# A change to a kernel

A Trainium2 kernel in Tile. Each change is traced through the code before it is run; then its result is given, and at the end why.

## The inputs

From the reference program:

~~~python
D_MODEL = 1024
BATCH = 1
SEQ = 128
DEPTH = 2
DEC_BATCH = 1
DEC_SEQ = 512
PAST_LEN = 128
GRID_W = 64
N_AH_LAYERS = (DEPTH + 1) // 2
N_ML_LAYERS = DEPTH // 2
A_HEADS = 4
A_KV_HEADS = 2
A_GROUP = A_HEADS // A_KV_HEADS
A_HEAD_DIM = 128
A_Q = A_HEADS * A_HEAD_DIM
A_KV = A_KV_HEADS * A_HEAD_DIM
Q_BLOCK = 128
ROPE_THETA = 10000.0
HY_CH = D_MODEL // 2
HY_BANDS = 8
HY_EMB = 1 + 2 * HY_BANDS
HY_W = 64
HY_TARGET = 1e-2
HY_FAST_PCT = 0.3
HY_SLOW_PCT = 1.5
HY_MAX_DECAY = math.log(HY_TARGET) / HY_FAST_PCT
HY_MIN_DECAY = math.log(HY_TARGET) / HY_SLOW_PCT
AH_IN = A_Q + 2 * A_KV + 3 * HY_CH
AH_OUT = A_Q + HY_CH
ML_HEADS = 8
ML_HEAD_DIM = D_MODEL // ML_HEADS
ML_W = ML_HEADS * ML_HEAD_DIM
ML_IN = 4 * ML_W + 4 * ML_HEADS
ML_CHUNK = 64
D_FF = 2816
NORM_EPS = 1e-6
NEG_BIG = -1e30
kernel_name = 'hybrid_diffusion_step'
~~~

The reference program's inputs, by name, type and shape:

~~~text
x_prompt: float32 [1, 128, 1024]
x_sample: float32 [1, 512, 1024]
cache_attn_k: float32 [1, 1, 128, 2, 128]
cache_attn_v: float32 [1, 1, 128, 2, 128]
state_mlstm_C: float32 [1, 1, 2, 8, 128, 128]
state_mlstm_n: float32 [1, 1, 2, 8, 128]
state_mlstm_m: float32 [1, 1, 2, 8]
c: float32 [1, 1024]
c_ctx: float32 [1024]
w_mod: float32 [2, 1024, 6144]
b_mod: float32 [2, 6144]
norm_mix_pre: float32 [2, 1024]
norm_mix_post: float32 [2, 1024]
norm_ffn_pre: float32 [2, 1024]
norm_ffn_post: float32 [2, 1024]
ffn_w_up: float32 [2, 1024, 5632]
ffn_conv_w: float32 [2, 3, 5632]
ffn_conv_b: float32 [2, 5632]
ffn_w_down: float32 [2, 2816, 1024]
ah_w_in: float32 [1, 1024, 2560]
ah_w_out: float32 [1, 1024, 1024]
attn_q_norm: float32 [1, 128]
attn_k_norm: float32 [1, 128]
hy_conv_w: float32 [1, 3, 1536]
hy_conv_b: float32 [1, 1536]
hy_w1: float32 [1, 17, 64]
hy_b1: float32 [1, 64]
hy_w2: float32 [1, 64, 64]
hy_b2: float32 [1, 64]
hy_w3: float32 [1, 64, 1024]
hy_b3: float32 [1, 1024]
hy_sin_freq: float32 [1, 2, 64]
hy_skip: float32 [1, 512]
ml_w_in: float32 [1, 1024, 4128]
ml_b_gates: float32 [1, 32]
ml_conv_w: float32 [1, 3, 2048]
ml_conv_b: float32 [1, 2048]
ml_head_norm: float32 [1, 1024]
ml_w_out: float32 [1, 1024, 1024]
~~~

## The kernel

This version passes the check below. Parts that the changes do not touch are left out, as marked.

~~~python
import math
from contextlib import ExitStack
import numpy as np
import concourse.bass as bass
import concourse.tile as tile
from concourse import mybir
from concourse._compat import with_exitstack
F32 = mybir.dt.float32
FR = mybir.dt.float32r
I32 = mybir.dt.int32
BF = mybir.dt.bfloat16
AF = mybir.ActivationFunctionType
ALU = mybir.AluOpType
AX = mybir.AxisListType
P = 128
D = 1024
KT = D // P
LS, LP = 512, 128
T = LS + LP
NTT = T // P
FF = 2816
NJ = FF // P
CUT = 384
HALVES = ((0, 1, 2), (3, 4))
EPS = 1e-6
DH = 128
NH = 4
NMH = 8
HC = 512
HE = 17
HW = 64
NEG = -1e30
MAGIC = 12582912.0
RSQ = 0x5F3759DF
VEC = {}
_n = 0
for _name, _w in (
    ("g_mix0", 8), ("g_ffn0", 8), ("g_mix1", 8), ("g_ffn1", 8),
    ("fw0", 132), ("fb0", 44), ("fw1", 132), ("fb1", 44),
    ("hw", 36), ("hb", 12), ("hskip", 4),
    ("mw", 48), ("mb", 16), ("mnorm", 8), ("gb", 1), ("m0", 1),
    ("c", 16), ("hf0", 1), ("hb1", 1), ("hf1", 1), ("hb2", 1),
    ("idst", 40), ("comb", 4), ("bm0", 48), ("bm1", 48),
):
    VEC[_name] = (_n, _n + _w)
    _n += _w
NV = _n
def bc(ap, shape):
    return ap.broadcast_to(list(shape))
class Order:
    LAT = 125.0
    TICK = 10240.0 / 3
    WARM = 1275.0
    LEAD = 2500.0
    SPARE = 7000.0
    def __init__(self):
        self.t = dict.fromkeys(("PE", "DVE", "ACT", "POOL", "SP"), 0.0)
        self.wrote = {}
        self.last = {}
        self.sides = []
        self.ready = set()
        self.cap = {"mm": 3, "aux": 2}
        self.slots = {k: [0.0] * n for k, n in self.cap.items()}
        self.fin = 0.0
        self.ticks = {}
        self.after = None
        self.dma = 0.0
        self.idle = lambda: False
    @property
    def clock(self):
        return self.t["PE"]
    @staticmethod
    def blocks(ap):
        d = ap.ap
        pitch = d[0][0] or 1
        lo = hi = ap.offset % pitch if pitch > 1 else 0
        for st, n in d[1:]:
            if st > 0:
                hi += st * (n - 1)
            else:
                lo += st * (n - 1)
        return ap.name, range(lo // P, hi // P + 1)
    def avail(self, aps):
        t = 0.0
        for ap in aps:
            nm, bl = self.blocks(ap)
            w = self.wrote.get(nm)
            if w:
                t = max([t] + [w[q] for q in bl if q in w])
        return t
    def issue(self, eng, cost, outs, ins, lat=0.0, rows=1.0):
        t = max(self.t[eng], self.avail(ins) + self.LAT)
        for o in outs + [i for i in ins if str(i.space) == bass.MemoryType.PSUM]:
            x = self.last.get(o.name)
            if x is not None and x[1] != eng:
                t = max(t, x[0] + self.LAT)
        if eng == "PE":
            q = int(t // self.TICK)
            self.ticks[q] = self.ticks.get(q, 0.0) + cost * rows
            if self.ticks.get(q - 1, 0.0) < self.WARM:
                cost *= 2
        e = t + cost
        self.t[eng] = e
        f = e + lat
        for o in outs:
            nm, bl = self.blocks(o)
            w = self.wrote.setdefault(nm, {})
            for q in bl:
                w[q] = f
        for o in list(outs) + list(ins):
            x = self.last.get(o.name)
            if x is None or x[0] < f:
                self.last[o.name] = (f, eng)
        self.fin = max(self.fin, f)
    def side_after(self, *aps):
        self.after = self.avail(aps)
    def side_free(self, ap):
        self.after = self.last[ap.name][0]
    def spawn(self, gen, after=(), low=0.0, lead=None):
        self.sides.append([max(self.clock, self.avail(after)), gen, (), low, self.LEAD if lead is None else lead])
    def when(self, s):
        r = s[2]
        if s[3] and not r:
            return max(s[0], self.t["DVE"] - s[3], self.t["ACT"] - s[3])
        t = max(s[0], self.t["DVE"] - s[4], self.t["ACT"] - s[4])
        if isinstance(r, str):
            return max(t, min(self.slots[r])) if self.slots[r] else None
        return t if all(k in self.ready for k in r) else None
    def step(self, s):
        keep, self.fin = self.fin, 0.0
        s[2] = ()
        try:
            d = next(s[1])
        except StopIteration:
            self.sides = [x for x in self.sides if x is not s]
            self.fin = keep
            return
        s[0] = max(self.fin, s[0])
        if self.after is not None:
            s[0], self.after = max(self.clock, self.after), None
        if isinstance(d, (list, str)):
            s[2] = d
        elif d is not None:
            s[0] = self.clock + d
        self.fin = keep
    def pump(self):
        while True:
            for s in self.sides:
                w = self.when(s)
                if w is not None and w <= self.clock:
                    self.step(s)
                    break
            else:
                if max(self.t["DVE"], self.t["ACT"]) > self.clock + self.SPARE or not self.idle():
                    return
    def first(self):
        return min(((w, n) for n, w in enumerate(map(self.when, self.sides)) if w is not None), default=(None, 0))
    def advance(self):
        w, n = self.first()
        assert w is not None, [(x[1].__name__, x[2]) for x in self.sides]
        self.step(self.sides[n])
    def until(self, t):
        self.pump()
        while True:
            w, n = self.first()
            if w is None or w >= max(t, self.clock):
                return
            self.step(self.sides[n])
    def need(self, keys):
        for k in keys:
            while k not in self.ready:
                self.advance()
    def drain(self):
        while self.sides:
            self.advance()
    def take(self, kind):
        while not self.slots[kind]:
            self.advance()
        self.until(min(self.slots[kind]))
    def got(self, kind, ap):
        assert self.slots[kind], ap.name
        t = min(self.slots[kind])
        self.slots[kind].remove(t)
        self.last[ap.name] = (t, "")
    def gave(self, kind, ap):
        self.slots[kind].append(self.last[ap.name][0])
class Lane:
    def __init__(self, od, engine, key):
        self.od, self.engine, self.key = od, engine, key
    def cost(self, op, outs, ins):
        n = 1
        for d in max(outs + ins, key=lambda a: a.free_size()).shape[1:]:
            n *= d
        psum = any(str(a.space) == bass.MemoryType.PSUM for a in outs + ins)
        if self.key == "DVE":
            if op in ("tensor_scalar", "tensor_copy") and not psum:
                return 0.52 * n + 70 + (60 if len(ins) > 1 else 0)
            return 1.04 * n + (130 if psum else 70)
        if self.key == "ACT":
            return 0.833 * n + 95 + (145 if len(ins) > 1 else 0)
        if op == "tensor_tensor":
            return 2.3 * n + 25
        return 1.05 * n + 25
    def __getattr__(self, op):
        f = getattr(self.engine, op)
        def call(*args, **kw):
# ... lines 207 to 211 left out
            if op == "dma_start":
                t = self.od.t
                n = outs[0].nbytes()
                self.od.issue("SP", 70.0, [], [])
                self.od.dma = max(self.od.dma, self.od.t["SP"], self.od.avail(ins)) + n / 400.0
                f_ = self.od.dma + 2000.0
                for o in outs:
                    nm, bl = self.od.blocks(o)
                    w = self.od.wrote.setdefault(nm, {})
                    for q in bl:
                        w[q] = f_
                self.od.fin = max(self.od.fin, f_)
                return r
            self.od.issue(self.key, self.cost(op, outs, ins), outs, ins)
            return r
        self.__dict__[op] = call
        return call
class Task:
    def __init__(self, run, src=None, prep=None, hold=False, keys=()):
        self.run, self.src, self.prep, self.hold, self.keys = run, src, prep, hold, keys
        self.w = None
class Bunch:
    def __init__(self, nc, od):
        self.tensor = nc.tensor
        self.vector, self.scalar = Lane(od, nc.vector, "DVE"), Lane(od, nc.scalar, "ACT")
        self.gpsimd, self.sync = Lane(od, nc.gpsimd, "POOL"), Lane(od, nc.sync, "SP")
@with_exitstack
def hybrid_step(ctx: ExitStack, tc: tile.TileContext, A: dict, O: dict):
    od = Order()
    nc = Bunch(tc.nc, od)
    ctx.enter_context(tc.manual_schedule())
    cst = ctx.enter_context(tc.tile_pool(name="cst", bufs=1))
    wp = ctx.enter_context(tc.tile_pool(name="wp", bufs=3))
    rw = ctx.enter_context(tc.tile_pool(name="rw", bufs=3))
    mw = ctx.enter_context(tc.tile_pool(name="mw", bufs=2))
    rp = ctx.enter_context(tc.tile_pool(name="rp", bufs=11))
    pp = ctx.enter_context(tc.tile_pool(name="pp", bufs=44))
    sp = ctx.enter_context(tc.tile_pool(name="sp", bufs=24))
    mmp = ctx.enter_context(tc.tile_pool(name="mmp", bufs=3, space=bass.MemoryType.PSUM))
    auxp = ctx.enter_context(tc.tile_pool(name="auxp", bufs=2, space=bass.MemoryType.PSUM))
    def const(shape, name, src=None, dt=F32):
        t = cst.tile(shape, dt, tag=name, name=name)
        if src is not None:
            nc.sync.dma_start(t, src)
        return t
    def page(name, dt=F32):
        return pp.tile([P, 648], dt, tag="pg", name=name)
    def row(name, dt=F32):
        return rp.tile([P, D], dt, tag="row", name=name)
    def small(name, n, dt=F32):
        return sp.tile([P, 8], dt, tag="sm", name=name)[:, :n]
    def mm(name):
        t = mmp.tile([P, 1024], F32, tag="mm", name=name)
        od.got("mm", t)
        return t
    def aux(name):
        t = auxp.tile([P, 512], F32, tag="aux", name=name)
        od.got("aux", t)
        return t
    def MM(out, lhsT, rhs, start=True, stop=True):
        r = nc.tensor.matmul(out, lhsT, rhs, start=start, stop=stop)
        n = 1
        for d in rhs.shape[1:]:
            n *= d
        t = max(107.0, n / 2.4 + 2.5)
        t = t if rhs.dtype == FR else max(214.0, 4 * n / 2.4 + 5.0)
        od.issue("PE", t, [out], [lhsT, rhs], 100.0, lhsT.shape[0] / P)
    def TR(out, in_, idn=None):
        r = nc.tensor.transpose(out, in_, ident if idn is None else idn)
        od.issue("PE", 107.0, [out], [in_], 100.0)
    vec = const([P, NV], "vec", A["vec"])
    ident = const([P, P], "ident", A["ident"])
    ones = const([P, P], "ones")
    nc.vector.memset(ones, 1.0)
    onesr = const([P, P], "onesr", dt=FR)
    nc.scalar.copy(onesr, ones)
    def V(name, i=0, n=1, p0=0, p1=P):
        o = VEC[name][0]
        return vec[p0:p1, o + i : o + i + n]
    def split(h, l, src, eng=None, copy=nc.scalar.copy):
        copy(h, src)
        (eng or nc.vector).tensor_tensor(l, src, h.bitcast(F32), op=ALU.subtract)
    def rsqrt(ss, n, scale, name, eps=EPS):
        v, y, q, a = (small(name + c, n) for c in "vyqa")
        nc.vector.tensor_scalar(v, ss, scale, eps, op0=ALU.mult, op1=ALU.add)
        nc.vector.tensor_scalar(y.bitcast(I32), v.bitcast(I32), -0.5, RSQ, op0=ALU.mult, op1=ALU.add)
        nc.vector.scalar_tensor_tensor(q, v, -0.5, y, op0=ALU.mult, op1=ALU.mult)
        for n in range(3):
            nc.vector.tensor_tensor(a, q, y, op=ALU.mult)
            if n < 2:
                nc.vector.scalar_tensor_tensor(q, a, 1.5, q, op0=ALU.add, op1=ALU.mult)
            nc.vector.scalar_tensor_tensor(y, a, 1.5, y, op0=ALU.add, op1=ALU.mult)
        return y
    SPLIT3 = ((0, 0), (1, 0), (0, 1))
    def mm3(out, lhs, rhs, first=True, last=True):
        for q, (a, b) in enumerate(SPLIT3):
            MM(out, lhs[a], rhs[b], first and q == 0, last and q == 2)
    def fm_part(out, w, act, c0, c1):
        for k in range(KT):
            if k % 2 == 0:
                od.until(od.avail([x[:, k * P : (k + 2) * P] for x in w] + [x[:, c0:c1] for x in act[k] + act[k + 1]]))
            mm3(out, [x[:, k * P : (k + 1) * P] for x in w], [x[:, c0:c1] for x in act[k]], k == 0, k == KT - 1)
            if k % 2:
                yield
    def fm_task(src, act, name, evac, needs=()):
        def run(w):
            od.need(needs)
            od.take("mm")
            ps = mm(name)
            yield from fm_part(ps[:, P:512], w, act, 0, CUT)
            yield from fm_part(ps[:, 512 : 512 + T - CUT], w, act, CUT, T)
            evac([(ps[:, P : P + T], 0, T)])
            od.gave("mm", ps)
        return Task(run, src)
    def fm_head(specs, act, needs_a, needs_b):
# ... lines 327 to 329 left out
        def early(n):
            def run(w):
                od.need(needs_a)
                if n % 2 == 0:
                    od.take("mm")
                    st[n] = mm(specs[n][1])
                    left[n] = min(2, n_ - n)
                st[n, "w"] = w
                o = n % 2 * 512
                yield from fm_part(st[n - n % 2][:, o : o + CUT], w, act, 0, CUT)
            return Task(run, specs[n][0], hold=n >= n_ - 3)
        def late(n):
            def run(w):
                od.need(needs_b)
                od.take("aux")
                pl = aux(specs[n][1] + "l")
                held = w is None
                yield from fm_part(pl[:, 0 : T - CUT], st[n, "w"] if held else w, act, CUT, T)
                m, o = n - n % 2, n % 2 * 512
                specs[n][2]([(st[m][:, o : o + CUT], 0, CUT), (pl[:, 0 : T - CUT], CUT, T)])
                od.gave("aux", pl)
                left[m] -= 1
                if not left[m]:
                    od.gave("mm", st[m])
                if held:
                    release()
            return Task(run, None if n >= n_ - 3 else specs[n][0])
        back = list(range(max(0, n_ - 3), n_)) + list(range(max(0, n_ - 3)))
        return [early(n) for n in range(n_)] + [late(n) for n in back]
    def fm_first(specs, act):
        st = []
        def take(n):
            def run(w):
                st.append(w)
                yield
            return Task(run, specs[n][0], hold=True)
        def all_(_):
            ps = []
            for n in range(3):
                od.take("mm")
                ps.append(mm(specs[n][1]))
            for k in range(KT):
                od.need([("k", k)])
                for n in range(3):
                    for o, c0, c1 in ((P, 0, CUT), (512, CUT, T)):
                        od.until(od.avail([x[:, k * P : (k + 1) * P] for x in st[n]] + [x[:, c0:c1] for x in act[k]]))
                        mm3(ps[n][:, o : o + c1 - c0], [x[:, k * P : (k + 1) * P] for x in st[n]],
                            [x[:, c0:c1] for x in act[k]], k == 0, k == KT - 1)
                    if k == KT - 1:
                        specs[n][2]([(ps[n][:, P : P + T], 0, T)])
                        od.gave("mm", ps[n])
                        release()
                    yield
        return [take(n) for n in range(3)] + [Task(all_)]
    def tm_tasks(lhs, src, nk, groups, name, finish, prep=None, needs=lambda k, g: (), single=False):
        out, held = [], {}
        def group(g, order):
            tiles, pss = groups[g], {}
            last = g == len(groups) - 1
            keep = KEEPL if last else KEEP
            def step(n, i):
                k = order[n]
                w, a = held[k], lhs(k, i, g)
                od.until(od.avail(list(w) + list(a)))
                for q, (x, y) in enumerate(SPLIT3):
                    for c in range(2):
                        s = slice(c * 512, c * 512 + 512)
                        MM(pss[i][:, s], a[x], w[y][:, s], n == 0 and q == 0, n == nk - 1 and q == 2)
            def make(n):
                k = order[n]
                old = g > 0 and n < KEEP
                def run(w):
                    od.need(needs(k, g))
                    if not old:
                        held[k] = w
                    if n == nk - 1 and not last and prep is not None:
                        for m in range(nk - 1, nk - 1 - KEEP, -1):
                            prep(order[m], g + 1)
                    if nk - keep <= n < nk - 1:
                        yield
                        return
                    for i in tiles:
                        if n == 0:
                            od.take("mm")
                            pss[i] = mm(f"{name}{g}_{i}")
                        for m in range(nk - keep, nk) if n == nk - 1 else (n,):
                            step(m, i)
                            if last and n == nk - 1 and i == tiles[-1]:
                                release()
                            yield
                        if n == nk - 1 and single:
                            finish(pss[i], i)
                    if n == nk - 1 and not single:
                        finish(dict(pss), tiles)
                    if old:
                        release()
                return Task(run, None if old else src(k), prep=None if prep is None or old else (lambda: prep(k, g)),
                            keys=needs(k, g), hold=n >= nk - keep)
            return [make(n) for n in range(nk)]
        order = list(range(nk))
        for g in range(len(groups)):
            out.append(group(g, order))
            order = order[: -KEEP - 1 : -1] + order[: nk - KEEP]
        return out
    KEEP = 3
    KEEPL = 2
# ... lines 436 to 438 left out
        for ps, c0, c1 in parts:
            nc.scalar.activation(z[:, c0:c1], ps, AF.Identity, bias=V(bname, m), scale=w(1))
        for ps, c0, c1 in parts:
# ... lines 442 to 452 left out
    mods = {}
    def mod_shift(l, s, pt, bias):
        m = const([P, KT, 2], f"mod_{l}{s}")
        pt3 = pt[:, 0:16].rearrange("p (k s) -> p k s", s=2)
        if bias:
            nc.vector.tensor_tensor(m, pt3, bc(V(f"bm{l}", 8 * s, 8).unsqueeze(2), [P, KT, 2]), op=ALU.add)
        src = m if bias else pt3
        if s in (1, 4):
            g = V(("g_mix" if s == 1 else "g_ffn") + str(l), 0, 8).unsqueeze(2)
            nc.vector.scalar_tensor_tensor(m, src, 1.0, bc(g, [P, KT, 2]), op0=ALU.add, op1=ALU.mult)
        elif not bias:
            nc.vector.tensor_copy(m, pt3)
        od.gave("aux", pt)
        mods[l, s] = m
        od.ready.add(("mod", l, s))
# ... lines 468 to 471 left out
    def early_load(n):
        while len(early["tiles"]) < min(n, len(early["blocks"])):
            q = len(early["tiles"])
            pool, tag = (mw, "mw") if q >= 6 else (wp, "wl" if q % 2 else "wh")
            t = pool.tile([P, 1024], F32, tag=tag, name=f"we{q}")
            nc.sync.dma_start(t.rearrange("p (j c) -> p j c", j=2), early["blocks"][q])
            early["tiles"].append(t)
    def mod_early(l, s, whole):
        st = {}
        nr = 2 if whole else 4
        def load_bias():
            st["r"] = row(f"modr{l}{s}")
            nc.sync.dma_start(st["r"][nr : nr + 1, :], A["b_mod"][l : l + 1, s * D : (s + 1) * D])
        early["bias"].append(load_bias)
        def finish():
            r = st["r"]
            yield
            yield "aux"
            pt = aux(f"modt{l}{s}")
            for k in range(KT):
                MM(pt[:, 2 * k : 2 * k + 2], r[0 : nr + 1, k * P : (k + 1) * P], V("comb", nr - 2, 2, 0, nr + 1))
            mod_shift(l, s, pt, False)
        def make(n, k):
            src = A["w_mod"][l, k * 256 : (k + 1) * 256, s * D + n * 512 : s * D + n * 512 + 512]
            src = src.rearrange("(j p) c -> p j c", p=P)
            if whole:
                q = len(early["blocks"])
                early["blocks"].append(src)
            def run(w):
                if k == 0:
                    od.take("aux")
                    st["acc"] = aux(f"mod{l}{s}{n}")
                acc = st["acc"]
                parts, c = ([early["tiles"][q]], sc) if whole else (w, scr)
                od.until(od.avail(parts))
                for j in range(2):
                    for m, x in enumerate(parts):
                        o = nr * (2 * k + j)
                        MM(acc[0:nr, :], c[:, o : o + nr], x[:, j * 512 : j * 512 + 512],
                           k == 0 and j == 0 and m == 0, k == 3 and j == 1 and m == len(parts) - 1)
                if whole and q in (1, 3, 5):
                    release()
                if k == 3:
                    nc.scalar.copy(st["r"][0:nr, n * 512 : n * 512 + 512], acc[0:nr, :])
                    od.gave("aux", acc)
                    if n == 1:
                        od.spawn(finish())
                yield
            return Task(run, None if whole else src)
        return [make(n, k) for n in range(2) for k in range(4)]
    def mod_section(l, s):
        def finish():
            yield
            if s not in (2, 5):
                yield "aux"
                pt = aux(f"modt{l}{s}")
                for k in range(KT):
                    for g in range(2):
                        MM(pt[:, 2 * k + g : 2 * k + g + 1], acc[g][:, k * P : (k + 1) * P], ones[:, 0:1])
                mod_shift(l, s, pt, True)
                return
            for g in range(2):
                t = row(f"gate{l}{s}{g}")
                h = mw.tile([P, D], FR, tag="mw", name=f"moda{l}{s}{g}")
                low = mw.tile([P, D], FR, tag="mw", name=f"modb{l}{s}{g}")
                split(h, low, acc[g])
                od.side_after(low)
                for n in range(2):
                    c = slice(n * 512, n * 512 + 512)
                    yield "aux"
                    pb = aux(f"modp{l}{s}{g}{n}")
                    MM(pb, onesr, h[:, c], True, False)
                    MM(pb, onesr, low[:, c], False, True)
                    nc.vector.tensor_tensor(t[:, c], pb, gain[:, c], op=ALU.mult)
                    od.gave("aux", pb)
                mods[l, s, g] = t
            od.ready.add(("mod", l, s))
        def load(k):
            w = mw.tile([P, D], F32, tag="mw", name=f"mw{l}{s}{k}")
            nc.sync.dma_start(w, A["w_mod"][l, k * P : (k + 1) * P, s * D : (s + 1) * D])
            return w
        w = [load(0)]
        acc = [row(f"acc{l}{s}{g}") for g in range(2)]
# ... lines 555 to 560 left out
            src = A["post_mix" if s == 2 else "post_ffn"][l : l + 1, :]
            nc.sync.dma_start(gain, src.broadcast_to([P, D]))
        for k in range(KT):
            if k + 1 < KT:
                if k:
                    od.side_free(w[k - 1])
                    yield
                w.append(load(k + 1))
            od.side_after(w[k])
            yield
            if k == 1 and s in (2, 5):
                for g, eng in enumerate((nc.vector, nc.gpsimd)):
                    for n in range(2):
                        r = acc[g][0:1, n * 512 : n * 512 + 512]
                        eng.tensor_tensor(r, r, bias[n][0:1, 0:512], op=ALU.add)
            c = sc[:, 2 * k : 2 * k + 2]
            if k == 0:
                nc.vector.tensor_scalar(acc[0], w[k], c[:, 0:1], None, op0=ALU.mult)
                nc.scalar.mul(acc[1], w[k], c[:, 1:2])
            else:
                nc.vector.scalar_tensor_tensor(acc[0], w[k], c[:, 0:1], acc[0], op0=ALU.mult, op1=ALU.add)
                nc.scalar.mul(w[k], w[k], c[:, 1:2])
                nc.gpsimd.tensor_tensor(acc[1], acc[1], w[k], op=ALU.add)
        od.side_after(*acc)
        yield
        yield from finish()
    def mod_chain(sections, keys):
        yield list(keys)
        for l, s in sections:
            yield from mod_section(l, s)
    SLACK0 = 6000.0
    SLACK1 = 2500.0
    SLACK2 = 500.0
    SLACK3 = 250.0
    SLACK4 = 1000.0
    def spawn_mods(slack, *sections, keys=()):
        def run(_):
            od.spawn(mod_chain(sections, keys), low=slack)
            yield
        return Task(run)
    def new_act(name):
        return [(page(f"{name}h{k}", FR), page(f"{name}l{k}", FR)) for k in range(KT)]
    def pre_norm(xs, tiles, l, s, act, name, key, xn):
        n = len(tiles)
        ss = small(name + "ss", n)
# ... lines 606 to 619 left out
        for i in tiles:
# ... lines 621 to 645 left out
            od.ready.add((key, l, i))
    def first_norm(xs, xT, tiles, junk):
        ss = small(f"x{tiles[0]}ss", len(tiles))
        for j, i in enumerate(tiles):
# ... lines 650 to 668 left out
    def first_mod(xT, act):
# ... lines 670 to 672 left out
        for k in range(KT):
            y = xT[k]
            nc.vector.tensor_scalar(y[:, 0:LS], y[:, 0:LS], gs[:, k, 0:1], sh[:, k, 0:1], op0=ALU.mult, op1=ALU.add)
            nc.scalar.activation(y[:, LS:T], y[:, LS:T], AF.Identity, bias=sh[:, k, 1:2], scale=gs[:, k, 1:2])
            split(act[k][0][:, 0:T], act[k][1][:, 0:T], y[:, 0:T], nc.gpsimd if k % 3 == 2 else nc.vector)
            od.ready.add(("k", k))
            yield 0
        for i in range(NTT):
            od.ready.add(("am", 0, i))
    ROWS = 4
    def boundary(pss, tiles, l, s, xs, nxt, name, key):
        n = len(tiles)
        ss = small(name + "ss", n)
        t = {}
        yield [("mod", l, s)]
        junk = page(name + "j").bitcast(BF)[:, 0:D]
        for j, i in enumerate(tiles):
            if nxt is not None and i >= ROWS:
                yield [(key, l + (s == 5), i - ROWS)]
            t[i] = row(f"{name}t{i}")
            nc.scalar.activation(junk, pss[i], AF.Square, accum_out=ss[:, j : j + 1])
            nc.vector.tensor_tensor(t[i], pss[i], mods[l, s, 0 if i < 4 else 1], op=ALU.mult)
            od.gave("mm", pss[i])
            yield 0
        od.side_after(ss)
        yield
        r = rsqrt(ss, n, 1.0 / D, name)
        for j, i in enumerate(tiles):
            nc.vector.scalar_tensor_tensor(xs[i], t[i], r[:, j : j + 1], xs[i], op0=ALU.mult, op1=ALU.add)
            yield 0
            if nxt is None:
                nc.sync.dma_start(O["y"][i * P : (i + 1) * P, :], xs[i])
        if nxt is None:
            return
        yield from pre_norm(xs, tiles, l + (s == 5), 3 if s == 2 else 0, nxt, name + "n", key, t)
# ... lines 708 to 711 left out
    PIB = float(np.nextafter(np.float32(np.pi), np.float32(0)))
    def sin_arg(ps, fname, bname, name):
        x = page(name + "x")[:HW, :T]
        k = page(name + "k")[:HW, :T]
        nc.vector.tensor_scalar(x, ps, V(bname, 0, 1, 0, HW), V(fname, 0, 1, 0, HW), op0=ALU.add, op1=ALU.mult)
        nc.vector.tensor_scalar(k, x, 1.0 / pi2, MAGIC, op0=ALU.mult, op1=ALU.add)
        nc.vector.tensor_scalar(k, k, MAGIC, None, op0=ALU.subtract)
        for cc in (C1, C2, C3):
            nc.vector.scalar_tensor_tensor(x, k, -cc, x, op0=ALU.mult, op1=ALU.add)
        nc.vector.tensor_scalar(x, x, PIB, -PIB, op0=ALU.min, op1=ALU.max)
        return x
    def block(b):
        if b == 4:
            return slice(LS, T)
        t0 = (b // 2) + 2 * P * (b % 2)
        return slice(t0, t0 + 2 * P - 1, 2)
# ... lines 728 to 776 left out
        ps = mm(f"hyf{b}")
# ... lines 778 to 791 left out
    def load_win(b):
        if b < 5:
            hy["win"][b] = page(f"win{b}")
            nc.sync.dma_start(hy["win"][b][:, 0:HC], A["hy_win"][b])
    G = []
    def filter_spectrum(ft):
# ... lines 798 to 804 left out
        ps = mm("gpp")
# ... lines 806 to 809 left out
        od.ready.add("G")
    def inline(gen):
        def run(_):
            for r in gen:
                if isinstance(r, str):
                    od.take(r)
                elif isinstance(r, list):
                    od.need(r)
                yield
        return Task(run)
# ... lines 820 to 836 left out
    def load_idft():
        hy["dfi"] = row("dfi")
        nc.sync.dma_start(hy["dfi"], A["idft_s"])
        nc.sync.dma_start(hy["dfp"][:, 256:512], A["idft_p"])
    def inverse(i, ab, yp):
        cl = (i % 2) * P
        ps = aux(f"iy{i}")
# ... lines 844 to 855 left out
        ps = aux(f"iz{i}")
# ... lines 857 to 863 left out
    def long_conv(hf):
# ... lines 865 to 872 left out
        ps = aux(f"vpp{hf}")
# ... lines 874 to 886 left out
        for ft in range(2):
            C, S = page(f"vc{ft}{hf}")[:, 0:512], page(f"vs{ft}{hf}")[:, 0:512]
# ... lines 889 to 910 left out
    def hy_out(i, z):
        yield [("y", i)]
        nc.gpsimd.tensor_tensor(vx[i][:, 0:T], z[:, 0:T], vx[i][:, 0:T], op=ALU.mult)
        mix[4 + i] = vx[i]
        od.ready.add(("mix", 4 + i))
    at = {}
    def attn_setup():
        at["rope"] = page("rope")[:, 0:512].rearrange("p (i a b) -> p i a b", i=4, a=2)
        nc.sync.dma_start(at["rope"], A["rope"])
        at["qkg"] = row("qkg")[:, 0:768].rearrange("p (a b) -> p a b", a=6)
        nc.sync.dma_start(at["qkg"], A["qk_gain"])
        at["T"] = [page(f"qkT{h}") for h in range(NH + 2)]
        at["kc"] = const([P, 2 * P], "kc", A["cache_kT"])
        at["vv"] = [page(f"vv{i}") for i in range(3)]
        at["v"] = [at["vv"][i // 2][:, (i % 2) * 256 : (i % 2) * 256 + 256] for i in range(6)]
        nc.sync.dma_start(at["v"][5], A["cache_v"])
# ... lines 927 to 974 left out
        ps = mm(f"s{nm}")
# ... lines 976 to 993 left out
        def transposed(u, p):
            kv, i, a = u
            nk = 5 if i < 4 else 1
            pt = mm(f"pt{kv}{i}{a}")
            for b in range(nk):
                TR(pt[:, b * P : (b + 1) * P], p[:, b * P : (b + 1) * P])
            pth[u] = page(f"pt{kv}{i}{a}")
            nc.scalar.copy(pth[u][:, 0 : nk * P], pt[:, 0 : nk * P])
            od.gave("mm", pt)
# ... lines 1003 to 1036 left out
    def out_proj(mix, wname, order, l, nxt, xs, halves, name):
        r = []
        key = lambda k: ("mix", l, order[k]) if l else ("mix", order[k])
        cur = {}
        def prep(k, g):
            c0, c1 = halves[g][0] * P, halves[g][-1] * P + P
            hh, hl = page(f"{name}h{k}{g}", FR), page(f"{name}l{k}{g}", FR)
            split(hh[:, 0 : c1 - c0], hl[:, 0 : c1 - c0], mix[order[k]][:, c0:c1])
            cur[g, k] = hh, hl
        for t in tm_tasks(
                lambda k, i, g: [x[:, (i - halves[g][0]) * P : (i - halves[g][0]) * P + P] for x in cur[g, k]],
                lambda k: A[wname][order[k] * P : (order[k] + 1) * P, :], KT, halves, name,
                lambda ps, t: od.spawn(boundary(ps, t, l, 2, xs, nxt(), f"{name}p{t[0]}", "af"), lead=BLEAD),
                prep=prep, needs=lambda k, g: [key(q) for q in range(KT)]):
            r += t
        return r
    def act_keys(tag, l, tiles):
        return [(tag, l, i) for i in tiles]
    def up_specs(l, act, hid):
        specs = []
        st = {}
        def gate(j):
            def f(ps):
                g = conv(ps, f"fw{l}", f"fb{l}", j, 2 * NJ, f"zg{l}{j}")
                nc.scalar.activation(g[:, 0:T], g[:, 0:T], AF.Gelu)
                st[j] = g
            return f
        def value(j):
            def f(ps):
                v = conv(ps, f"fw{l}", f"fb{l}", NJ + j, 2 * NJ, f"zu{l}{j}")
                hid[j] = page(f"hid{l}{j}")
                nc.gpsimd.tensor_tensor(hid[j][:, 0:T], st.pop(j)[:, 0:T], v[:, 0:T], op=ALU.mult)
            return f
# ... lines 1070 to 1073 left out
    NPRE, PREH = 5, 5
    def ffn(l, act, nxt, xs):
        hid, cur = {}, {}
        specs = up_specs(l, act, hid)
        ka, kb = act_keys("af", l, HALVES[0]), act_keys("af", l, HALVES[1])
        ts = fm_head(specs[:NPRE], act, ka, kb)
        ts += [fm_task(s, act, n, f) for s, n, f in specs[NPRE:]]
        def prep(k, g):
            c0, c1 = HALVES[g][0] * P, HALVES[g][-1] * P + P
            hh, hl = page(f"hh{l}{k}{g}", FR), page(f"hl{l}{k}{g}", FR)
            split(hh[:, 0 : c1 - c0], hl[:, 0 : c1 - c0], hid[k][:, c0:c1])
            cur[g, k] = hh, hl
        for t in tm_tasks(
                lambda k, i, g: [x[:, (i - HALVES[g][0]) * P : (i - HALVES[g][0]) * P + P] for x in cur[g, k]],
                lambda k: A["w_down"][l, k * P : (k + 1) * P, :], NJ, HALVES, f"dn{l}",
                lambda ps, t: od.spawn(boundary(ps, t, l, 5, xs, nxt and nxt(), f"f{l}p{t[0]}", "am"), lead=BLEAD), prep=prep):
            ts += t
        return ts
    class Lazy:
        def __init__(self, name):
            self.name, self.t = name, None
        def __call__(self):
            if self.t is None:
                self.t = new_act(self.name)
            return self.t
        def __getitem__(self, k):
            return self()[k]
    R = 40
# ... lines 1102 to 1104 left out
    def gates(parts):
        gi, gf = page("gi")[:R, :T], page("gf")[:R, :T]
        for pg, c0, c1 in parts:
            nc.scalar.activation(gi[:, c0:c1], pg[0:R], AF.Identity, bias=V("gb", 0, 1, 0, R))
            nc.scalar.activation(gf[:, c0:c1], pg[64 : 64 + R], AF.Identity, bias=V("gb", 0, 1, 64, 64 + R))
        od.spawn(gate_chain(gi, gf))
    def gate_chain(gi, gf):
# ... lines 1112 to 1160 left out
        sel = cst.tile([104, R], FR, tag="sel", name="sel")
# ... lines 1162 to 1180 left out
        ps = aux("wsp")
        MM(ps[:, 0:80], ones[:R, :], wsd.rearrange("p d h c -> p (d h c)"))
        wsb = cst.tile([P, 2, 8, 5], F32, tag="wsb", name="wsb")
# ... lines 1184 to 1189 left out
    LAG, VLAG = 2, 3
    def head_specs(h):
        def silu2(m, key, name):
            def f(ps):
                z = conv(ps, "mw", "mb", m, 16, "z" + name)
                th = page("t" + name)
                nc.scalar.activation(th[:, 0:T], z[:, 0:T], AF.Tanh, scale=0.5)
                nc.vector.scalar_tensor_tensor(z[:, 0:T], th[:, 0:T], 1.0, z[:, 0:T], op0=ALU.add, op1=ALU.mult)
                hp[h, key] = z
                if key == "k":
                    od.spawn(head_mix(h), [z[:, 0:T]], lead=MLEAD)
            return f
        def ogate(parts):
            o = page(f"mos{h}")
            nc.scalar.activation(o[:, 0:T], parts[0][0], AF.Tanh, scale=0.5)
            nc.gpsimd.tensor_scalar(o[:, 0:T], o[:, 0:T], 0.5, 0.5, op0=ALU.mult, op1=ALU.add)
            hp[h, "o"] = o
            od.ready.add(("o", h))
# ... lines 1208 to 1211 left out
        def transpose(v):
            yield
            yield "mm"
            ps = mm(f"vT{h}")
            for c in range(5):
                TR(ps[:, c * P : (c + 1) * P], v[:, c * P : (c + 1) * P])
            v1 = page(f"v1{h}")[:, 0:645].rearrange("p (c e) -> p c e", c=5)
            nc.scalar.copy(v1[:, :, 0:P], c5(ps[:, 0:T]))
            od.gave("mm", ps)
            nc.gpsimd.memset(v1[:, :, P : P + 1], 1.0)
            hp[h, "v"] = v1
        def evac(parts):
            v = page(f"mvs{h}")
            for ps, c0, c1 in parts:
                nc.scalar.copy(v[:, c0:c1], ps)
            od.spawn(transpose(v), [v], lead=TLEAD)
# ... lines 1228 to 1259 left out
        ps = mm(f"it{nm}")
# ... lines 1261 to 1273 left out
        ps = mm(f"in{nm}")
# ... lines 1275 to 1311 left out
        ps = mm(f"kT{h}")
# ... lines 1313 to 1323 left out
        ps = mm(f"ST{h}")
# ... lines 1325 to 1344 left out
        ps = mm(f"hT{h}")
# ... lines 1346 to 1357 left out
    def u_spec(m):
        def f(ps):
            z = conv(ps, "hw", "hb", m, 12, f"zh{m}")
            zz[m] = z
            if m >= 8:
                od.spawn(gated_value(m - 8, zz.pop(m - 4), zz.pop(m)), lead=HLEAD)
                if m == 8:
                    od.spawn(hyena_rest(), lead=HLEAD)
            elif m < 4:
                od.spawn(hy_out(m, zz.pop(m)), lead=OLEAD)
        return (A["w_u"][m], f"u{m}", f)
    def hyena_rest():
        for hf in range(2):
            yield from long_conv(hf)
    HLEAD = 4000.0
    QLEAD = 2500.0
    ALEAD = 5000.0
    BLEAD = 2500.0
    MLEAD = 2500.0
    TLEAD = 5000.0
    DLEAD = 2500.0
    OLEAD = 2500.0
    ms = [x for i in range(4) for x in (4 + i, 8 + i)]
    k0, k1 = act_keys("am", 0, HALVES[0]), act_keys("am", 0, HALVES[1])
    tasks.append(spawn_mods(SLACK0, (0, 3), keys=k0 + k1))
# ... lines 1383 to 1387 left out
    def begin_attn(_):
        attn_setup()
        yield
    def spawn_attn(_):
        attend()
        yield
# ... lines 1394 to 1396 left out
    xs = [None] * NTT
    def load_x(_):
        od.need([("mod", 0, 3), ("mod", 0, 4)] + [("qk", i) for i in range(NTT)])
        for i in range(NTT):
            xs[i] = row(f"x{i}")
            nc.sync.dma_start(xs[i], A["x"][i * P : (i + 1) * P, :])
        yield
# ... lines 1404 to 1407 left out
    tasks.append(spawn_mods(SLACK2, (1, 0), (1, 1), (0, 5), (1, 3), (1, 4), keys=act_keys("af", 0, range(NTT))))
    tasks += ffn(0, act1, act2, xs)
    def consts1(_):
        ml["msk"] = const([P, 2, P], "msk", A["tmask"])
        ml["n"] = const([P, 16], "ntile")
        yield
# ... lines 1414 to 1427 left out
    act3 = Lazy("a3")
    tasks += out_proj(mix1, "w_out1", list(range(8)), 1, act3, xs, HALVES, "o1")
    def fin_n(_):
        od.need([("pc", h, d) for h in range(NMH) for d in range(2)])
        nc.sync.dma_start(O["new_n"], ml["n"])
        yield
    tasks.append(Task(fin_n))
    tasks.append(spawn_mods(SLACK4, (1, 5), keys=act_keys("af", 1, range(NTT))))
    tasks += ffn(1, act3, None, xs)
    wt_tasks = [t for t in tasks if t.src is not None]
    state = {"dma": 0, "split": 0, "live": 3, "raws": 3}
    NEXT, BUFS = 1, 3
    AWAY = 0.0
    def issue(n):
        while state["dma"] < min(n, len(wt_tasks)):
            t = wt_tasks[state["dma"]]
            t.raw = rw.tile([P, 1024], F32, tag="raw", name=f"wr{state['dma']}")
            three = len(t.src.shape) == 3
            if state["dma"] >= 3:
                od.dma = max(od.dma, od.last[wt_tasks[state["dma"] - 3].raw.name][0])
            nc.sync.dma_start(t.raw.rearrange("p (j c) -> p j c", j=2) if three else t.raw, t.src)
            state["dma"] += 1
    def prefetch(ahead=NEXT):
        n = state["cur"]
        done = False
        while state["split"] < len(wt_tasks) and state["live"] < BUFS:
            q = state["split"]
            t = wt_tasks[q]
            if q <= n:
                od.need(t.keys)
            elif q > n + ahead or not all(k in od.ready for k in t.keys):
                return done
            issue(q + 1)
            if q > n and od.avail([t.raw]) > od.clock + AWAY:
                return done
            h = wp.tile([P, 1024], FR, tag="wh", name=f"wh{q}")
            l = wp.tile([P, 1024], FR, tag="wl", name=f"wl{q}")
            split(h, l, t.raw)
            t.w = (h, l)
            if t.prep is not None:
                t.prep()
            state["live"] += 1
            state["split"] += 1
            issue(state["split"] + state["raws"])
            done = True
            if ahead > NEXT:
                return done
        return done
    def release():
        state["live"] -= 1
        issue(state["split"] + state["raws"])
        prefetch()
    state["cur"] = -1
    od.idle = lambda: prefetch(9)
    def load_x0(tiles):
        for i in tiles:
            nc.sync.dma_start(xa[i], A["x"][i * P : (i + 1) * P, :])
# ... lines 1485 to 1505 left out
    nc.sync.dma_start(hy["dfp"][:, 0:256], A["dft_p"])
    xT = [page(f"xT{k}") for k in range(KT)]
    junk = page("xj").bitcast(BF)[:, 0:D]
    od.spawn(filters())
    od.spawn(first_norm(xa, xT, range(NTT), junk), [xa[0]])
    od.spawn(first_mod(xT, act0))
    for t in tasks:
        if t.src is not None:
            state["cur"] = wt_tasks.index(t)
        prefetch()
        for _ in t.run(t.w):
            od.pump()
        if t.src is not None and not t.hold:
            release()
    od.drain()
def _consts():
    f64 = np.float64
    out = {"ident": np.eye(P, dtype=np.float32)}
    def parts(n, t, f, sc=1.0):
        a = 2.0 * np.pi * (f[:, None] + 0.5) * t[None, :] / n
        return np.cos(a) * sc, np.sin(a) * sc
    f = np.arange(256, dtype=f64)
    p = np.arange(256, dtype=f64)
    s = np.zeros((2, P, 4, 256))
# ... lines 1530 to 1560 left out
    row = np.repeat(np.arange(LS // 64), 64).astype(np.float32)
    colp = np.tile(np.arange(64), LS // 64).astype(np.float32)
# ... lines 1563 to 1576 left out
def _layout(i):
    f = np.float32
    A = _consts()
    A["x"] = np.concatenate([i["x_sample"][0], i["x_prompt"][0]], 0)
    def tiles(w):
        k, m = w.shape
        return np.ascontiguousarray(w.reshape(k // P, P, m // P, P).transpose(2, 1, 0, 3)).reshape(m // P, P, k)
    def cols(v):
        return v.reshape(-1, P).T
# ... lines 1586 to 1611 left out
    vec = np.zeros((P, NV), f)
    def put(name, a):
        vec[: a.shape[0], VEC[name][0] : VEC[name][1]] = a
    for l in range(2):
# ... lines 1616 to 1631 left out
    put("hf1", i["hy_sin_freq"][0, 1][:, None])
    put("hb1", i["hy_b1"][0][:, None])
    put("hb2", i["hy_b2"][0][:, None])
    ids = np.zeros((P, 40), f)
    ids[0:40] = np.eye(40)
    ids[64:104] = np.eye(40)
    put("idst", ids)
    comb = np.zeros((5, 4), f)
    for g in range(2):
        comb[[g, 2], g] = 1.0
        comb[[g, g + 2, 4], 2 + g] = 1.0
    put("comb", comb)
    for l in range(2):
        put(f"bm{l}", cols(i["b_mod"][l]))
    A["vec"] = vec
    return {k: np.ascontiguousarray(v) for k, v in A.items()}
_OUTS = {
    "y": (T, D), "new_k": (P, 256), "new_v": (P, 256),
    "new_C": (2, 8, P, P), "new_n": (P, 16), "new_m": (16, 1),
}
def kernel(**inputs):
# ... lines 1653 to 1656 left out
    A = {k: nc.dram_tensor(f"in_{k}", a.shape, mybir.dt.from_np(a.dtype), kind="ExternalInput").ap()
         for k, a in arrays.items()}
    O = {k: nc.dram_tensor(f"out_{k}", s, F32, kind="ExternalOutput").ap() for k, s in _OUTS.items()}
# ... lines 1660 to 1673 left out
~~~

## The check

Each version is built for the chip and then run in the instruction-level simulator with its race detector on. The run must end, and the outputs must be finite and agree with the reference within bounds. A version can fail by a data race, a semaphore race, a deadlock, NaN or inf, wrong values, a read of memory that it has not written, or a refusal by the build. The simulator fills memory that was never written with NaN and refuses most reads of bytes that still belong to an earlier tile. Tile gives a tile its slot at its first write; tiles of one tag take their slots in the order in which the code first writes them, while other ready work may be reordered; a deadlock over slots is found when the kernel is built.

## Change 1, to the kernel above

~~~diff
--- before.py
+++ after.py
@@ -40,7 +40,7 @@
     ("hw", 36), ("hb", 12), ("hskip", 4),
     ("mw", 48), ("mb", 16), ("mnorm", 8), ("gb", 1), ("m0", 1),
     ("c", 16), ("hf0", 1), ("hb1", 1), ("hf1", 1), ("hb2", 1),
-    ("idst", 40), ("comb", 4), ("bm0", 48), ("bm1", 48),
+    ("idst", 40), ("comb", 4), ("half", 2), ("bm0", 48), ("bm1", 48),
 ):
     VEC[_name] = (_n, _n + _w)
     _n += _w
@@ -53,6 +53,7 @@
     WARM = 1275.0
     LEAD = 2500.0
     SPARE = 7000.0
+    TIGHT = 3000.0
     def __init__(self):
         self.t = dict.fromkeys(("PE", "DVE", "ACT", "POOL", "SP"), 0.0)
         self.wrote = {}
@@ -69,6 +70,9 @@
     @property
     def clock(self):
         return self.t["PE"]
+    @property
+    def urgent(self):
+        return any(s[5] for s in self.sides)
     @staticmethod
     def blocks(ap):
         d = ap.ap
@@ -116,8 +120,9 @@
         self.after = self.avail(aps)
     def side_free(self, ap):
         self.after = self.last[ap.name][0]
-    def spawn(self, gen, after=(), low=0.0, lead=None):
-        self.sides.append([max(self.clock, self.avail(after)), gen, (), low, self.LEAD if lead is None else lead])
+    def spawn(self, gen, after=(), low=0.0, lead=None, urgent=False):
+        t = max(self.clock, self.avail(after))
+        self.sides.append([t, gen, (), low, self.LEAD if lead is None else lead, urgent])
     def when(self, s):
         r = s[2]
         if s[3] and not r:
@@ -151,7 +156,8 @@
                     self.step(s)
                     break
             else:
-                if max(self.t["DVE"], self.t["ACT"]) > self.clock + self.SPARE or not self.idle():
+                spare = self.TIGHT if self.urgent else self.SPARE
+                if max(self.t["DVE"], self.t["ACT"]) > self.clock + spare or not self.idle():
                     return
     def first(self):
         return min(((w, n) for n, w in enumerate(map(self.when, self.sides)) if w is not None), default=(None, 0))
@@ -223,9 +229,11 @@
                 self.od.fin = max(self.od.fin, f_)
                 return r
             self.od.issue(self.key, self.cost(op, outs, ins), outs, ins)
+            LOG.append((r.ins.name, self.key, self.od.t[self.key]))
             return r
         self.__dict__[op] = call
         return call
+LOG = []
 class Task:
     def __init__(self, run, src=None, prep=None, hold=False, keys=()):
         self.run, self.src, self.prep, self.hold, self.keys = run, src, prep, hold, keys
@@ -276,9 +284,11 @@
         t = max(107.0, n / 2.4 + 2.5)
         t = t if rhs.dtype == FR else max(214.0, 4 * n / 2.4 + 5.0)
         od.issue("PE", t, [out], [lhsT, rhs], 100.0, lhsT.shape[0] / P)
+        LOG.append((r.ins.name, "PE", od.t["PE"]))
     def TR(out, in_, idn=None):
         r = nc.tensor.transpose(out, in_, ident if idn is None else idn)
         od.issue("PE", 107.0, [out], [in_], 100.0)
+        LOG.append((r.ins.name, "PE", od.t["PE"]))
     vec = const([P, NV], "vec", A["vec"])
     ident = const([P, P], "ident", A["ident"])
     ones = const([P, P], "ones")
@@ -523,11 +533,18 @@
         def finish():
             yield
             if s not in (2, 5):
+                t, a, b = mw.tile([P, D], F32, tag="mw", name=f"modf{l}{s}"), slice(0, 64), slice(64, P)
+                nc.sync.dma_start(t[a, :], acc[0][b, :])
+                nc.sync.dma_start(t[b, :], acc[1][a, :])
+                yield
+                nc.vector.tensor_tensor(t[a, :], t[a, :], acc[0][a, :], op=ALU.add)
+                FOLD.tensor_tensor(t[b, :], t[b, :], acc[1][b, :], op=ALU.add)
+                od.side_after(t)
+                yield
                 yield "aux"
                 pt = aux(f"modt{l}{s}")
                 for k in range(KT):
-                    for g in range(2):
-                        MM(pt[:, 2 * k + g : 2 * k + g + 1], acc[g][:, k * P : (k + 1) * P], ones[:, 0:1])
+                    MM(pt[:, 2 * k : 2 * k + 2], t[:, k * P : (k + 1) * P], V("half", 0, 2))
                 mod_shift(l, s, pt, True)
                 return
             for g in range(2):
@@ -584,6 +601,7 @@
         od.side_after(*acc)
         yield
         yield from finish()
+    FOLD = nc.gpsimd
     def mod_chain(sections, keys):
         yield list(keys)
         for l, s in sections:
@@ -1046,7 +1064,7 @@
         for t in tm_tasks(
                 lambda k, i, g: [x[:, (i - halves[g][0]) * P : (i - halves[g][0]) * P + P] for x in cur[g, k]],
                 lambda k: A[wname][order[k] * P : (order[k] + 1) * P, :], KT, halves, name,
-                lambda ps, t: od.spawn(boundary(ps, t, l, 2, xs, nxt(), f"{name}p{t[0]}", "af"), lead=BLEAD),
+                lambda ps, t: od.spawn(boundary(ps, t, l, 2, xs, nxt(), f"{name}p{t[0]}", "af"), lead=BLEAD, urgent=True),
                 prep=prep, needs=lambda k, g: [key(q) for q in range(KT)]):
             r += t
         return r
@@ -1086,7 +1104,7 @@
         for t in tm_tasks(
                 lambda k, i, g: [x[:, (i - HALVES[g][0]) * P : (i - HALVES[g][0]) * P + P] for x in cur[g, k]],
                 lambda k: A["w_down"][l, k * P : (k + 1) * P, :], NJ, HALVES, f"dn{l}",
-                lambda ps, t: od.spawn(boundary(ps, t, l, 5, xs, nxt and nxt(), f"f{l}p{t[0]}", "am"), lead=BLEAD), prep=prep):
+                lambda ps, t: od.spawn(boundary(ps, t, l, 5, xs, nxt and nxt(), f"f{l}p{t[0]}", "am"), lead=BLEAD, urgent=True), prep=prep):
             ts += t
         return ts
     class Lazy:
@@ -1437,6 +1455,7 @@
     wt_tasks = [t for t in tasks if t.src is not None]
     state = {"dma": 0, "split": 0, "live": 3, "raws": 3}
     NEXT, BUFS = 1, 3
+    POOLX = 0.0
     AWAY = 0.0
     def issue(n):
         while state["dma"] < min(n, len(wt_tasks)):
@@ -1462,7 +1481,9 @@
                 return done
             h = wp.tile([P, 1024], FR, tag="wh", name=f"wh{q}")
             l = wp.tile([P, 1024], FR, tag="wl", name=f"wl{q}")
-            split(h, l, t.raw)
+            at = max(od.t["ACT"], od.avail([t.raw])) + 950.0
+            slow = not od.urgent or max(od.t["POOL"], at) + POOLX > max(od.t["DVE"], at)
+            split(h, l, t.raw, nc.vector if slow else nc.gpsimd)
             t.w = (h, l)
             if t.prep is not None:
                 t.prep()
@@ -1512,8 +1533,10 @@
     for t in tasks:
         if t.src is not None:
             state["cur"] = wt_tasks.index(t)
-        prefetch()
-        for _ in t.run(t.w):
+        prefetch(0)
+        for n, _ in enumerate(t.run(t.w)):
+            if n == 0:
+                prefetch()
             od.pump()
         if t.src is not None and not t.hold:
             release()
@@ -1641,6 +1664,7 @@
         comb[[g, 2], g] = 1.0
         comb[[g, g + 2, 4], 2 + g] = 1.0
     put("comb", comb)
+    put("half", np.repeat(np.eye(2, dtype=f), P // 2, 0))
     for l in range(2):
         put(f"bm{l}", cols(i["b_mod"][l]))
     A["vec"] = vec
~~~

### Trace

1. The hunks in order.
   - VEC gains `("half", 2)`; NV grows by 2, and `bm0` and `bm1` move.
   - Order gains `TIGHT`, the property `urgent`, and a sixth side field. `pump` uses a smaller spare while an urgent side lives.
   - `Lane.call`, `MM` and `TR` append to a global `LOG`.
   - `finish` in `mod_section` (s not 2 or 5) folds `acc` into one "mw" tile by two SBUF DMAs and two adds, then runs 8 matmuls with N=2 into the same aux bank.
   - `FOLD = nc.gpsimd` is new. Both `boundary` spawns pass `urgent=True`.
   - `prefetch` may put the weight subtraction on GpSimd. The main loop calls `prefetch(0)` before a task and `prefetch()` after its first yield.
   - `put("half", ...)` fills the new columns.

2. Who writes the columns of `half`? `np.repeat(np.eye(2), 64, 0)` has shape (128, 2): rows 0..63 are [1,0] and rows 64..127 are [0,1]. `put` writes `vec[:128, o:o+2]`, and the slice width is 2. The `bm` readers use the same dict as `put`, and `const([P, NV])` follows NV. The first read comes long after the DMA of `vec`, and that dependency is tracked. The addition costs 8 bytes per partition.

3. Does the fold keep the sums? With a=0:64 and b=64:128, `t[a] <- acc[0][b]` and then `t[a] += acc[0][a]`, so row r<64 holds acc0[r]+acc0[r+64]. `t[b] <- acc[1][a]` and then `+= acc[1][b]`, so rows 64..127 hold the pairs of acc1. The matmul for k=0 writes pt[:,0:2] = t[:,0:128].T @ half. Column 0 sums rows 0..63, the full column sum of acc0; column 1 sums rows 64..127, the full sum of acc1. k=4 writes columns 8:10 and k=7 writes 14:16. `mod_shift` reads `pt[:, 0:16]` with s fastest, the same layout as the old 2k+g. Every matmul has start and stop set, so each overwrites its own columns. The Trainium skill's PSUM page says the first matmul flag clears bits and not data, so earlier columns survive.

4. Are the operands legal? The DVE add has all operands at partition 0, and the GpSimd add has all at partition 64, 64 partitions by 1024 in SBUF. No operand of either is PSUM. Both inputs of each add start in one quadrant. The matmul takes F32 with F32, 128 stationary columns. The DMAs move F32 to F32, SBUF to SBUF, with the partition in dim 0. All 128 rows of `t` are written by the two DMAs before the matmuls read them.

5. Is anything unordered? The DMAs read `acc[0]`, last written by DVE, and `acc[1]`, last written by GpSimd. The adds read `t` after the DMAs. The core Pool work is per partition, and any cross-engine wait comes from Tile's access tracking, `manual_schedule` or not. The code does not use `tile_critical`. No semaphore is hand written.

6. Can the "mw" slot of `t` deadlock? The pool has 2 slots. At k=6 `w[7]` is loaded, and at k=7 no load occurs. When `finish` reaches `t`, all reads of w[6] and w[7] have been emitted: the scale and the accumulate for each k precede it. So `t` takes a slot whose release depends only on emitted work. The next section's `load(0)` takes the other slot. At its k=0, `load(1)` takes the slot of `t`, whose last reads, the 8 matmuls, were emitted before `finish` returned. `mod_chain` runs sections one after another.
   - Could a second chain enter at the new yields? The (1,5) chain waits on keys `af` 1, whose norm lies after the modulations of the chain gated on `af` 0. A chain paused in its k loop already holds two unread tiles, while here only one is held. The hidden spawns cannot be checked; the printed lines show no worse state.

7. Can the SP queue block itself? The fold DMA waits for `acc`, which needs w[7], issued earlier on the same queue. Weight DMAs emitted later are delayed, but nothing emitted before the fold needs them. No cycle exists.

8. Rows: `acc` previously had its last reads after the "aux" yield; now they are emitted before it. The row pool of 11 is therefore held no longer in emission order, apart from one added yield. `side_after(t)` reads `wrote`, which both the Lane DMA path and `issue` fill. The following plain `yield` consumes it, and `yield "aux"` then sets the slot condition so that `aux()` finds a slot.

9. Do six-field sides fit all users? `when` reads s[0], s[2], s[3] and s[4]; `step` compares identity; `urgent` reads s[5]. `spawn` is the only printed appender. `od.idle` is replaced by a callable before the main loop.

10. Does `prefetch(0)` still give each task its weights? For a task with index n, q<=n is served while `live < BUFS`, as before; only q=n+1 is postponed. `t.run(t.w)` is evaluated after `prefetch(0)`, so `t.w` is set.
   - First trip: `state["live"]` is 3 from the early tiles. Releases at q 1, 3 and 5 of the early blocks bring it down and themselves prefetch.
   - Middle trip, down projection at n=nk-1 with KEEP=3: three pairs are held, live is 3, so the late `prefetch()` does nothing. The `old` tasks of the next group each release one pair after their reads.
   - Last trip: `split` equals the list length and the while loop ends.
   - A task with no yield skips the look-ahead, and the next `prefetch(0)` covers it.

11. Can the later prefetch call re-enter a generator? It stands in the main loop body, when the task is suspended, and with q>n it returns instead of calling `od.need`. The q<=n case is already served by then. Its `prep` for the next block reads `hid[k]` that was set earlier; delay can only make it safer. `issue` reads `od.last` of raw index dma-3, which is below `split`, so it was split and logged.

12. Is the GpSimd subtraction sound? `split(h, l, t.raw, nc.gpsimd)` writes an FR tile from two F32 SBUF inputs, the form `first_mod` already uses on `act`. The wl slot wait points to PE reads emitted before `live` fell. The name `at` becomes local to `prefetch`, which never reads the attention dict; the outer `at` stays intact. `POOLX` is assigned before any call. The tile `l` is not touched by another engine before PE.

13. `LOG` uses `r.ins.name`. The line that assigns `r` in `Lane` is left out, while `MM` and `TR` show it taken from the builder call. `LOG` is defined at module level before any call. Whether every instruction returns an object with `ins` is not printed, and the verdict does not rest on it.

14. Smaller spare in `pump` only makes early splitting stop sooner, so page and weight demand at any point does not rise from it.

15. Forecast: no fault follows from the printed lines. The riskiest access is the fold tile `t` in the two-slot "mw" tag. It is closed by the k=7 trip, after which all reads of w[6] and w[7] are emitted, and by the matmuls preceding the return of `finish`. What remains is the shifted emission order against the row and page pools, and the `ins` attribute. A pass is expected.

Verdict before the run: it passes the check (chance of passing: 85 in 100).

### Result

The version deadlocked.

~~~text
DeadlockException: Deadlock detected!
Tile f0p0t2_7265 (needed by I-7267, InstTensorTensor from kernel.py::213) is waiting for a slot of tag 'row' of pool 'rp' (bufs=11); all of that tag's slots are held by acc140_6986, acc141_6987, f0p0t0_7259, f0p0t1_7262, gate050_6291, gate051_6378, x0_2786, x1_2788, x2_2790, x3_2792, x4_2794.
Tile wr119_7358 (needed by I-7359, InstDMACopy from kernel.py::213) is waiting for a slot of tag 'raw' of pool 'rw' (bufs=3); all of that tag's slots are held by wr116_7160, wr117_7306, wr118_7330.
If the tiles on a line above must be live at the same time, raise bufs= for their tag or give some of them another tag.
  line 1684, in kernel: with tile.TileContext(nc) as tc:
~~~

## Trying a fix

Line one of the message: tag `row`, `bufs=11`. The first `boundary` of `ffn(0, ...)` asks for `f0p0t2` while five `x`, two `gate05`, `f0p0t0`, `f0p0t1`, `acc140` and `acc141` hold the slots: 5 + 2 + 3 + 2 = 12. The chain runs (0, 5), (1, 3), (1, 4), but `boundary` waits only for `("mod", 0, 5)`, so only modelled time kept it behind section (1, 4). The fold with its added `yield`s in `finish`, like the changed prefetching, shifts that time; the last reads of `acc14` are now emitted after `f0p0t2`. `wr119` on line two is likely blocked behind this. A repair can make this `boundary` wait for the later sections too, as `load_x` does for (0, 3) and (0, 4). A twelfth row costs 4 KiB per partition; moving (0, 5) last would shift its left-out allocations.

~~~diff
--- before.py
+++ after.py
@@ -703,5 +703,5 @@
         ss = small(name + "ss", n)
         t = {}
-        yield [("mod", l, s)]
+        yield [("mod", l, s)] + [("mod", 1, q) for q in (3, 4) if (l, s) == (0, 5)]
         junk = page(name + "j").bitcast(BF)[:, 0:D]
         for j, i in enumerate(tiles):
~~~

`mod_shift` sets `("mod", 1, 4)` after the fold has read both `acc14` rows, so the boundary then needs 5 + 2 + 3 = 10 rows, and `f0p3t3` makes 11. The chain needs only `af` 0 and free aux slots, so `od.take("mm")` can advance it while the boundary waits. The risk is the shifted order of pages and of left-out chains, where a second tight spot may show. The row count itself is closed. Chance of passing: 80 in 100.

The patched version passed the check.

The pass confirms that the added keys remove this overlap, and with it the wait of `wr119`; the patched version was not run on a chip. In the count of the try, eleven tiles hold the slots, and the twelfth is `f0p0t2` itself. The patch cures the fault but gives up overlap of both `boundary` runs of `ffn(0, ...)` with sections (1, 3) and (1, 4). Key (1, 3) is redundant, since `mod_chain` runs in order. "The chain needs only `af` 0 and free aux slots" is false: each section also takes at least two `row` tiles, and `mw` tiles. The share of the prefetch change was not run alone, and the remark on left-out allocations is a guess.

## Why change 1 failed

Tile gives a tile its slot at its first write, and the slot is freed by the earlier holder's last access. If, in a kernel that like this one is under `tc.manual_schedule()`, that access is emitted behind the waiting write on the same engine stream, or depends on work behind it, and no other slot of the tag can come free, the wait blocks its own release. Here the waiting write is the product `nc.vector.tensor_tensor(t[i], pss[i], ...)`, and the fold's add into `t[a, :]`, which reads `acc[0]`, is also vector work. The message shows that `acc140` was still held, but not which of its accesses was outstanding; that it was the fold's add is inferred. In the printed lines of the earlier kernel, only modelled timing kept the section and the `boundary` apart.

On a chip. The build stops while the instructions are being ordered, so no program exists and nothing reaches a chip.

The trace in hindsight. Step 8 went wrong. It said "The row pool of 11 is therefore held no longer in emission order, apart from one added yield" and never counted who shares the pool. The diff adds two yields before `yield "aux"`. The first stands between the fold DMAs and the adds, which are now the last `acc` reads, and `step` takes its resume time from `self.fin`, which holds the modelled DMA completions. Other sides can therefore be emitted in that wait. The second, set by `od.side_after(t)`, comes after those reads. The step's count of one added yield is right for `acc`; its conclusion that the rows are otherwise held no longer does not follow, because the new wait can outlast the old one.

The guard `i >= ROWS` with `ROWS = 4` skips tiles 0, 1 and 2, so it gives no protection there. The same hole stands in the passing kernel, where no printed key closes it.

Step 6 examined the "mw" tag alone and a second chain, but not a `boundary` running beside the chain. Step 14 treated a smaller spare as harmless without asking how it moves emission order. Step 15 was wrong to call the fold tile in the "mw" tag the riskiest access and to forecast a pass: the row pool, which it left as a remainder, was the fault. Step 13's doubt about `ins` did not come true: the patched version built and passed with those calls in it.

To carry over. When a change lengthens or reorders a side generator that holds pooled tiles, add up the tag's slots for every generator that can be emitted between its first write and last read. If the sum can exceed `bufs`, a wait is harmless only where the release does not depend on work behind it. Otherwise add a slot, or find an explicit key or fixed emission order, not modelled timing, that keeps the sum within `bufs`.
